# A change to a kernel

A Trainium2 kernel in Tile for eight cores. Each change is traced through the code before it is run; then its result is given, and at the end why.

## The inputs

From the reference program:

~~~python
D_MODEL = 1024
BATCH = 1
SEQ = 2048
DEPTH = 1
N_MIXERS = 4
BLOCK = 128
EPS = 1e-6
SB_HEADS = 16
SB_HEAD_DIM = D_MODEL // SB_HEADS
SB_WIDTH = SB_HEADS * SB_HEAD_DIM
GM_WIDTH = 2 * D_MODEL
GM_CHUNK = 128
GM_GROUPS = 16
CV_WIDTH = 2 * D_MODEL
CV_KERNEL = 31
FX_HEADS = 16
FX_HEAD_DIM = D_MODEL // FX_HEADS
FX_WIDTH = FX_HEADS * FX_HEAD_DIM
kernel_name = "hybrid_sb_gmlp_conv_fox_trunk"
_drawn_inputs = setup_float32
def setup_float32(seed: int = 0) -> dict:
    key = jax.random.key(0)
    ks = iter(jax.random.split(key, 32))
    nA, nB, nC, nD = _layer_counts()
    f32 = jnp.float32
    def nrm(shape, scale):
        return jax.random.normal(next(ks), shape, f32) * scale
    def gain(n, width):
        return 1.0 + nrm((n, width), 0.02)
    d_in = D_MODEL ** -0.5
    return {
        "x": nrm((BATCH, SEQ, D_MODEL), 1.0),
        "a_norm": gain(nA, D_MODEL),
        "a_w_in": nrm((nA, D_MODEL, 4 * SB_WIDTH), d_in),
        "a_w_out": nrm((nA, SB_WIDTH, D_MODEL), SB_WIDTH ** -0.5),
        "b_norm": gain(nB, D_MODEL),
        "b_w_in": nrm((nB, D_MODEL, 3 * GM_WIDTH), d_in),
        "b_v_ln_g": gain(nB, GM_WIDTH),
        "b_v_ln_b": nrm((nB, GM_WIDTH), 0.02),
        "b_w_s": nrm((nB, GM_GROUPS, GM_CHUNK, GM_CHUNK), GM_CHUNK ** -0.5),
        "b_b_s": 1.0 + nrm((nB, GM_GROUPS, GM_CHUNK), 0.1),
        "b_w_out": nrm((nB, GM_WIDTH, D_MODEL), GM_WIDTH ** -0.5),
        "c_norm": gain(nC, D_MODEL),
        "c_w_in": nrm((nC, D_MODEL, 3 * CV_WIDTH), d_in),
        "c_conv_w": nrm((nC, CV_KERNEL, CV_WIDTH), CV_KERNEL ** -0.5),
        "c_conv_b": nrm((nC, CV_WIDTH), 0.02),
        "c_ln_g": gain(nC, CV_WIDTH),
        "c_ln_b": nrm((nC, CV_WIDTH), 0.02),
        "c_w_out": nrm((nC, CV_WIDTH, D_MODEL), CV_WIDTH ** -0.5),
        "d_norm": gain(nD, D_MODEL),
        "d_w_in": nrm((nD, D_MODEL, 4 * FX_WIDTH + FX_HEADS), d_in),
        "d_b_f": 3.0 + nrm((nD, FX_HEADS), 0.5),
        "d_w_out": nrm((nD, FX_WIDTH, D_MODEL), FX_WIDTH ** -0.5),
        "final_norm": 1.0 + nrm((D_MODEL,), 0.02),
    }
def setup_float32(seed=0):
    import zlib
    import numpy as np
    out = dict(_drawn_inputs(seed))
    spreads = {}
    factors = {'a_norm': 4.658, 'final_norm': 2.825}
    for name, (base, spread) in spreads.items():
        noise = np.random.default_rng([zlib.crc32(name.encode()), seed]).standard_normal(out[name].shape)
        drawn = base * np.exp(spread * noise) if base else spread * noise
        out[name] = __import__('jax').numpy.asarray(drawn.astype(out[name].dtype))
    for name, factor in factors.items():
        out[name] = (out[name] * factor).astype(out[name].dtype)
    return out
def setup_inputs():
    return {k: jnp.asarray(v).astype(jnp.bfloat16) for k, v in setup_float32(0).items()}
~~~

## The kernel

This version passes the check below.

~~~python
from contextlib import ExitStack
from concourse import mybir
import concourse.bass as bass
from concourse.masks import make_identity
BF = mybir.dt.bfloat16
F32 = mybir.dt.float32
I32 = mybir.dt.int32
ACT = mybir.ActivationFunctionType
ALU = mybir.AluOpType
AX = mybir.AxisListType
ENG = mybir.EngineType
GR = [list(range(8))]
NC = 4
NEG = -1.0e30
TSTICK = 32.0
def input_shard_spec():
    return {}
def gather(tc, dst, src, pattern):
    with tc.collective(replica_groups=GR, shared_outs=[dst], sems=1) as cc:
        (r,) = cc.sems
        n = cc.remote_dma_broadcast_einops(dst, src, remote_sem=r, repeat=pattern)
        cc.wait_inc(r, n, acquire=[dst])
def alltoall(tc, dst, src, pattern):
    with tc.collective(replica_groups=GR, shared_outs=[dst], sems=1) as cc:
        (r,) = cc.sems
        n = cc.remote_dma_broadcast_einops(dst, src, remote_sem=r, rearrange=pattern)
        cc.wait_inc(r, n, acquire=[dst])
def kernel(tc, ins, outs):
    nc = tc.nc
    out = outs[0]
    x, a_norm, w_in, w_out, fnorm = ins["x"], ins["a_norm"], ins["a_w_in"], ins["a_w_out"], ins["final_norm"]
    pid = nc.sync.partition_id()
    with ExitStack() as es:
        cst = es.enter_context(tc.sbuf_pool(name="cst", bufs=1))
        wk = es.enter_context(tc.sbuf_pool(name="wk", bufs=2))
        psZ = es.enter_context(tc.psum_pool(name="psZ", bufs=1))
        psP = es.enter_context(tc.psum_pool(name="psP", bufs=3))
        psO = es.enter_context(tc.psum_pool(name="psO", bufs=1))
        psM = es.enter_context(tc.psum_pool(name="psM", bufs=1))
        def T(shape, dt, name):
            return cst.tile(shape, dt, name=name)
        x0 = [T([128, 1024], BF, f"x0{t}") for t in range(4)]
        for t in range(4):
            nc.sync.dma_start(out=x0[t][:], in_=x[0, 128 * t:128 * t + 128, :])
        an = T([8, 128], BF, "an")
        nc.scalar.dma_start(out=an[:], in_=a_norm[0, :].rearrange("(k p) -> k p", p=128))
        wt = {}
        for nm in "qkvg":
            wt[nm] = T([128, 8, 128], BF, "w" + nm)
        for nm in "qkgv":
            s = "qkvg".index(nm)
            nc.sync.dma_start(out=wt[nm][:], in_=w_in[0, :, bass.ds(pid * 128 + 1024 * s, 128)]
                              .rearrange("(k p) m -> p k m", p=128))
        xt = [T([128, 1024], BF, "xt0"), T([64, 1024], BF, "xt1")]
        for c in range(1, 4):
            p, a = (c - 1) // 2, (c - 1) % 2
            nc.sync.dma_start(out=xt[p][64 * a:64 * a + 64, :], in_=x[0, bass.ds(pid * 64 + 512 * c, 64), :])
        xr = T([128, NC, 512], BF, "xr")
        for h in range(2):
            for c in range(NC):
                nc.sync.dma_start(out=xr[64 * h:64 * h + 64, c, :],
                                  in_=x[0, bass.ds(pid * 64 + 512 * c, 64), 512 * h:512 * h + 512])
        wo = T([128, 8, 1024], BF, "wo")
        for k in range(0, 8, 2):
            nc.sync.dma_start(out=wo[:, k:k + 2, :], in_=w_out[0, 128 * k:128 * k + 256, :].rearrange("(k p) d -> p k d", p=128))
        fn = T([128, 512], BF, "fn")
        for h in range(2):
            nc.sync.dma_start(out=fn[64 * h:64 * h + 64, :],
                              in_=fnorm[512 * h:512 * h + 512].partition_broadcast(64))
        ident = T([128, 128], BF, "ident")
        make_identity(nc, ident[:])
        cst_half = T([128, 1], F32, "mhalf")
        nc.vector.memset(cst_half[:], -0.5)
        mask = T([128, 4, 64], BF, "mask")
        nc.vector.memset(mask[:], 0.0)
        for a in range(2):
            nc.gpsimd.affine_select(out=mask[64 * a:64 * a + 64], in_=mask[64 * a:64 * a + 64], pattern=[[0, 4], [1, 64]],
                                    compare_op=ALU.is_gt, fill=NEG, base=0, channel_multiplier=-1)
        negm = T([128, 64], BF, "negm")
        nc.vector.memset(negm[:], NEG)
        tri = [T([128, 128], BF, f"tri{a}") for a in range(2)]
        for a in range(2):
            nc.vector.memset(tri[a][:], -1.0)
            nc.gpsimd.affine_select(out=tri[a][:], in_=tri[a][:], pattern=[[-1, 128]], compare_op=ALU.is_gt,
                                    fill=0.0, base=0, channel_multiplier=1)
        nc.vector.memset(tri[0][64:128, 0:64], 0.0)
        nc.vector.memset(tri[0][0:64, 64:128], -1.0)
        nones = T([128, 128], BF, "nones")
        nc.vector.memset(nones[:], -1.0)
        pairs = T([128, 128], F32, "pairs")
        nc.gpsimd.memset(pairs[:], 0.0)
        for base in (0, 64, -64):
            nc.gpsimd.affine_select(out=pairs[:], in_=pairs[:], pattern=[[-1, 128]], compare_op=ALU.not_equal,
                                    fill=1.0, base=base, channel_multiplier=1)
        def rstd_of(ss, name, n=128):
            r = wk.tile([128, 1], F32, name=name + "_ms")
            nc.gpsimd.tensor_scalar(out=r[0:n], in0=ss, scalar1=1.0 / 1024, scalar2=1e-6, op0=ALU.mult, op1=ALU.add)
            q = wk.tile([128, 1], F32, name=name + "_rs")
            nc.gpsimd.tensor_tensor(out=q[0:n], in0=r[0:n], in1=cst_half[0:n], op=ALU.pow)
            return q
        gps_ = psM.tile([128, 8], BF, name="gps", tag="m")
        nc.tensor.transpose(gps_[:], an[:], ident[0:8, 0:8])
        gcol = T([128, 8, 1], BF, "gcol")
        nc.vector.tensor_copy(gcol[:, :, 0], gps_[:])
        gcolf = T([128, 8], F32, "gcolf")
        nc.vector.tensor_copy(gcolf[:], gps_[:])
        def norm_transposed(src, n):
            junk = wk.tile([128, 1024], BF, name="junk")
            ss = wk.tile([128, 1], F32, name="ss")
            nc.scalar.activation(out=junk[0:n], in_=src, func=ACT.Square, accum_out=ss[0:n])
            rs = rstd_of(ss[0:n], "n1", n)
            xn = wk.tile([128, 1024], BF, name="xn")
            nc.vector.tensor_scalar(out=xn[0:n], in0=src, scalar1=rs[0:n], scalar2=None, op0=ALU.mult)
            tp = psP.tile([128, 8, n], BF, name="tp", tag="pp")
            for k in range(8):
                nc.tensor.transpose(tp[:, k, :], xn[0:n, 128 * k:128 * k + 128], ident[0:n, 0:n])
            return tp
        xT = [None] * 4
        xT0 = T([128, 8, 512], BF, "xT0")
        def start0(t):
            tp = norm_transposed(x0[t][:], 128)
            nc.vector.tensor_tensor(out=xT0[:, 0:4, 128 * t:128 * t + 128], in0=tp[:, 0:4, :],
                                    in1=gcol[:, 0:4].to_broadcast([128, 4, 128]), op=ALU.mult)
            for k in range(4, 8):
                nc.scalar.activation(out=xT0[:, k, 128 * t:128 * t + 128], in_=tp[:, k, :], func=ACT.Copy,
                                     scale=gcolf[:, k:k + 1])
        def start1(p):
            n = 128 if p == 0 else 64
            tp = norm_transposed(xt[p][:], n)
            for a in range(n // 64):
                c = 1 + 2 * p + a
                src = T([128, 8, 64], BF, f"ags{c}")
                nc.vector.tensor_tensor(out=src[:], in0=tp[:, :, 64 * a:64 * a + 64],
                                        in1=gcol[:].to_broadcast([128, 8, 64]), op=ALU.mult)
                dst = T([128, 8, 8, 64], BF, f"xT{c}")
                gather(tc, dst[:], src[:], "R p k t -> S p R k t")
                xT[c] = dst
        def xcols(c, k):
            return xT0[:, k, :] if c == 0 else xT[c][:, :, k, :]
        flg = T([128, NC, 8], F32, "flg")
        st = [dict() for _ in range(NC)]
        def qk_proj(c):
            s = st[c]
            for nm in "qk":
                ps = psP.tile([128, 512], F32, name="pp" + nm, tag="pp")
                for k in range(8):
                    nc.tensor.matmul(ps[:], lhsT=wt[nm][:, k, :], rhs=xcols(c, k), start=(k == 0), stop=(k == 7))
                sb = T([128, 512], BF, f"{nm}T{c}")
                if nm == "q":
                    nc.vector.tensor_scalar(out=sb[:], in0=ps[:], scalar1=0.125, scalar2=None, op0=ALU.mult)
                else:
                    nc.scalar.activation(out=sb[:], in_=ps[:], func=ACT.Copy)
                s[nm] = sb
        def v_proj(c):
            s = st[c]
            ps = psP.tile([128, 4, 128], F32, name="ppv", tag="pp")
            for b in range(4):
                for k in range(8):
                    if c == 0:
                        nc.tensor.matmul(ps[:, b, :], lhsT=xT0[:, k, 128 * b:128 * b + 128], rhs=wt["v"][:, k, :],
                                         start=(k == 0), stop=(k == 7))
                    else:
                        for a in range(2):
                            nc.tensor.matmul(ps[64 * a:64 * a + 64, b, :], lhsT=xT[c][:, 2 * b + a, k, :], rhs=wt["v"][:, k, :],
                                             start=(k == 0), stop=(k == 7), skip_group_check=True)
            sb = T([128, 4, 128], BF, f"v{c}")
            nc.scalar.activation(out=sb[:], in_=ps[:], func=ACT.Copy, scale=0.5)
            s["v"] = sb
            vb = T([128, 4, 128], BF, f"vb{c}")
            nc.vector.tensor_copy(vb[0:64], sb[0:64])
            nc.vector.tensor_copy(vb[64:128, 1:4], sb[64:128, 0:3])
            if c == 0:
                nc.vector.memset(vb[64:128, 0], 0.0)
            else:
                nc.vector.tensor_copy(vb[64:128, 0], st[c - 1]["v"][64:128, 3])
            s["vb"] = vb
        def g_proj(c):
            s = st[c]
            ps = psP.tile([128, 512], F32, name="ppg", tag="pp")
            for k in range(8):
                nc.tensor.matmul(ps[:], lhsT=wt["g"][:, k, :], rhs=xcols(c, k), start=(k == 0), stop=(k == 7))
            th = wk.tile([128, 512], F32, name="th")
            nc.scalar.activation(out=th[:], in_=ps[:], func=ACT.Tanh, scale=0.5)
            sg = T([128, 512], F32, f"sg{c}")
            nc.vector.scalar_tensor_tensor(out=sg[:], in0=th[:], scalar=1.0, in1=ps[:], op0=ALU.add, op1=ALU.mult)
            s["sg"] = sg
        def par(ap, a):
            return ap.rearrange("p (b a t) -> p a b t", a=2, t=64)[:, a]
        def scores(c):
            s = st[c]
            Z = [psZ.tile([128, 512], F32, name=f"Z{h}") for h in range(2)]
            s["Z"] = Z
            def mm(h, a, cols, lhsT, rhs, first):
                nc.tensor.matmul(Z[h][64 * a:64 * a + 64, cols], lhsT=lhsT, rhs=rhs, start=first, stop=False, skip_group_check=True)
            hs = [slice(0, 64), slice(64, 128)]
            q, k = s["q"], s["k"]
            for i in range(4):
                for a in range(2):
                    j = 2 * i + a
                    cols = slice(64 * j, min(64 * j + 128, 512))
                    for h in range(2):
                        mm(h, a, cols, k[hs[h], 64 * j:64 * j + 64], q[hs[h], cols], i == 0)
            for h in range(2):
                cols = slice(0, 64)
                if c == 0:
                    mm(h, 1, cols, ident[hs[h], hs[h]], negm[hs[h], :], False)
                else:
                    mm(h, 1, cols, st[c - 1]["k"][hs[h], 448:512], q[hs[h], cols], False)
            for a in range(2):
                for h in range(2):
                    nc.tensor.matmul(par(Z[h][64 * a:64 * a + 64], a), lhsT=ident[hs[h], hs[h]], rhs=mask[hs[h]],
                                     start=False, stop=False, skip_group_check=True)
            s["sp"], s["sb"] = [], []
            for h in range(2):
                sp = wk.tile([128, 512], F32, name=f"sp{h}")
                nc.scalar.activation(out=sp[:], in_=Z[h][:], func=ACT.Softplus)
                sb = wk.tile([128, 512], BF, name=f"sb{h}")
                nc.vector.tensor_copy(sb[:], sp[:])
                s["sp"].append(sp)
                s["sb"].append(sb)
        def tris(c):
            s = st[c]
            s["w"] = []
            for h in range(2):
                for a in range(2):
                    nc.tensor.matmul(par(s["Z"][h], a), lhsT=tri[a][:], rhs=par(s["sb"][h], a),
                                     start=False, stop=True, skip_group_check=True)
            F = psM.tile([128, 8], F32, name="F", tag="m")
            for h in range(2):
                for b in range(4):
                    nc.tensor.matmul(F[:, 4 * h + b:4 * h + b + 1], lhsT=s["sb"][h][:, 128 * b:128 * b + 128], rhs=nones[:, 0:1],
                                     start=True, stop=True, skip_group_check=True)
            for h in range(2):
                lw = wk.tile([128, 512], F32, name=f"lw{h}")
                nc.vector.tensor_tensor(out=lw[:], in0=s["Z"][h][:], in1=s["sp"][h][:], op=ALU.subtract)
                w = wk.tile([128, 512], BF, name=f"w{h}")
                nc.scalar.activation(out=w[:], in_=lw[:], func=ACT.Exp)
                s["w"].append(w)
            nc.vector.tensor_copy(flg[:, c, :], F[:])
        def av(c):
            s = st[c]
            O = psO.tile([128, 512], F32, name="O")
            for j in range(8):
                for h in range(2):
                    hs = slice(64 * h, 64 * h + 64)
                    cs = slice(64 * j, 64 * j + 64)
                    vv = s["v"] if j % 2 else s["vb"]
                    nc.tensor.matmul(O[hs, cs], lhsT=vv[:, j // 2, hs], rhs=s["w"][h][:, cs], start=True, stop=True, skip_group_check=True)
            og = wk.tile([128, 512], BF, name="og")
            nc.vector.tensor_tensor(out=og[:], in0=O[:], in1=s["sg"][:], op=ALU.mult)
            oall = T([128, 8, 64], BF, f"oall{c}")
            alltoall(tc, oall[:], og[:], "R p (S f) -> S p R f")
            s["oall"] = oall
        def outp(c):
            s = st[c]
            Y = psM.tile([128, 512], F32, name="Y", tag="m")
            for k in range(8):
                for h in range(2):
                    nc.tensor.matmul(Y[64 * h:64 * h + 64, :], lhsT=s["oall"][:, k, :], rhs=wo[:, k, 512 * h:512 * h + 512],
                                     start=(k == 0), stop=(k == 7), skip_group_check=True)
            r = wk.tile([128, 512], F32, name="r")
            nc.vector.tensor_tensor(out=r[:], in0=Y[:], in1=xr[:, c, :], op=ALU.add)
            junk = wk.tile([128, 512], BF, name="junk2")
            ss = wk.tile([128, 1], F32, name="ss2")
            nc.scalar.activation(out=junk[:], in_=r[:], func=ACT.Square, accum_out=ss[:])
            s["r"], s["ss"] = r, ss
        def fin(c):
            s = st[c]
            pr = psM.tile([128, 1], F32, name="pr", tag="m")
            nc.tensor.matmul(pr[:], lhsT=pairs[:], rhs=s["ss"][:], start=True, stop=True)
            ms = wk.tile([128, 1], F32, name="ss3")
            nc.vector.tensor_copy(ms[:], pr[:])
            rs = rstd_of(ms[:], "n2")
            y = wk.tile([128, 512], BF, name="y")
            nc.vector.scalar_tensor_tensor(out=y[:], in0=s["r"][:], scalar=rs[:], in1=fn[:], op0=ALU.mult, op1=ALU.mult)
            big = T([128, 8, 512], BF, f"big{c}")
            gather(tc, big[:], y[:], "R p f -> S p R f")
            for h in range(2):
                nc.sync.dma_start(out=out[0, 512 * c:512 * c + 512, :].rearrange("(r t) (a f) -> a t r f", r=8, a=2)[h],
                                  in_=big[64 * h:64 * h + 64, :, :])
        with tc.manual_schedule(engines={ENG.PE, ENG.Activation, ENG.Pool}):
            for t in range(4):
                start0(t)
            qk_proj(0)
            start1(0)
            scores(0)
            g_proj(0)
            start1(1)
            v_proj(0)
            tris(0)
            qk_proj(1)
            av(0)
            scores(1)
            g_proj(1)
            v_proj(1)
            outp(0)
            tris(1)
            fin(0)
            qk_proj(2)
            av(1)
            scores(2)
            g_proj(2)
            v_proj(2)
            outp(1)
            tris(2)
            fin(1)
            qk_proj(3)
            av(2)
            scores(3)
            g_proj(3)
            v_proj(3)
            tris(3)
            outp(2)
            av(3)
            fin(2)
            outp(3)
            fin(3)
~~~

## The check

Each version is built for the chip and then run in the instruction-level simulator with its race detector on. The run must end, and the outputs must be finite and agree with the reference within bounds. A version can fail by a data race, a semaphore race, a deadlock, NaN or inf, wrong values, a read of memory that it has not written, or a refusal by the build. The simulator fills memory that was never written with NaN and refuses most reads of bytes that still belong to an earlier tile. Tile gives a tile its slot at its first write; tiles of one tag take their slots in the order in which the code first writes them, while other ready work may be reordered; a deadlock over slots is found when the kernel is built.

## Change 1, to the kernel above

~~~diff
--- before.py
+++ after.py
@@ -15,16 +15,6 @@
 TSTICK = 32.0
 def input_shard_spec():
     return {}
-def gather(tc, dst, src, pattern):
-    with tc.collective(replica_groups=GR, shared_outs=[dst], sems=1) as cc:
-        (r,) = cc.sems
-        n = cc.remote_dma_broadcast_einops(dst, src, remote_sem=r, repeat=pattern)
-        cc.wait_inc(r, n, acquire=[dst])
-def alltoall(tc, dst, src, pattern):
-    with tc.collective(replica_groups=GR, shared_outs=[dst], sems=1) as cc:
-        (r,) = cc.sems
-        n = cc.remote_dma_broadcast_einops(dst, src, remote_sem=r, rearrange=pattern)
-        cc.wait_inc(r, n, acquire=[dst])
 def kernel(tc, ins, outs):
     nc = tc.nc
     out = outs[0]
@@ -36,7 +26,7 @@
         psZ = es.enter_context(tc.psum_pool(name="psZ", bufs=1))
         psP = es.enter_context(tc.psum_pool(name="psP", bufs=3))
         psO = es.enter_context(tc.psum_pool(name="psO", bufs=1))
-        psM = es.enter_context(tc.psum_pool(name="psM", bufs=1))
+        psM = es.enter_context(tc.psum_pool(name="psM", bufs=2))
         def T(shape, dt, name):
             return cst.tile(shape, dt, name=name)
         x0 = [T([128, 1024], BF, f"x0{t}") for t in range(4)]
@@ -47,26 +37,31 @@
         wt = {}
         for nm in "qkvg":
             wt[nm] = T([128, 8, 128], BF, "w" + nm)
-        for nm in "qkgv":
+        def load_w(nm):
             s = "qkvg".index(nm)
             nc.sync.dma_start(out=wt[nm][:], in_=w_in[0, :, bass.ds(pid * 128 + 1024 * s, 128)]
                               .rearrange("(k p) m -> p k m", p=128))
+        load_w("q")
+        load_w("k")
         xt = [T([128, 1024], BF, "xt0"), T([64, 1024], BF, "xt1")]
         for c in range(1, 4):
             p, a = (c - 1) // 2, (c - 1) % 2
             nc.sync.dma_start(out=xt[p][64 * a:64 * a + 64, :], in_=x[0, bass.ds(pid * 64 + 512 * c, 64), :])
+        load_w("g")
+        load_w("v")
         xr = T([128, NC, 512], BF, "xr")
         for h in range(2):
             for c in range(NC):
                 nc.sync.dma_start(out=xr[64 * h:64 * h + 64, c, :],
                                   in_=x[0, bass.ds(pid * 64 + 512 * c, 64), 512 * h:512 * h + 512])
         wo = T([128, 8, 1024], BF, "wo")
-        for k in range(0, 8, 2):
-            nc.sync.dma_start(out=wo[:, k:k + 2, :], in_=w_out[0, 128 * k:128 * k + 256, :].rearrange("(k p) d -> p k d", p=128))
         fn = T([128, 512], BF, "fn")
-        for h in range(2):
-            nc.sync.dma_start(out=fn[64 * h:64 * h + 64, :],
-                              in_=fnorm[512 * h:512 * h + 512].partition_broadcast(64))
+        def late_loads():
+            for k in range(0, 8, 4):
+                nc.scalar.dma_start(out=wo[:, k:k + 4, :], in_=w_out[0, 128 * k:128 * k + 512, :].rearrange("(k p) d -> p k d", p=128))
+            for h in range(2):
+                nc.scalar.dma_start(out=fn[64 * h:64 * h + 64, :],
+                                    in_=fnorm[512 * h:512 * h + 512].partition_broadcast(64))
         ident = T([128, 128], BF, "ident")
         make_identity(nc, ident[:])
         cst_half = T([128, 1], F32, "mhalf")
@@ -92,11 +87,25 @@
         for base in (0, 64, -64):
             nc.gpsimd.affine_select(out=pairs[:], in_=pairs[:], pattern=[[-1, 128]], compare_op=ALU.not_equal,
                                     fill=1.0, base=base, channel_multiplier=1)
-        def rstd_of(ss, name, n=128):
-            r = wk.tile([128, 1], F32, name=name + "_ms")
+        onesf = T([128, 128], F32, "onesf")
+        nc.gpsimd.memset(onesf[:], 1.0)
+        wrm = T([128, 512], BF, "wrm")
+        nc.vector.memset(wrm[:], 1.0)
+        xT = [None] + [T([128, 8, 8, 64], BF, f"xT{c}") for c in range(1, 4)]
+        oall = [T([128, 8, 64], BF, f"oall{c}") for c in range(NC)]
+        big = [T([128, 8, 512], BF, f"big{c}") for c in range(NC)]
+        cc = es.enter_context(tc.collective(replica_groups=GR, sems=11,
+                                            shared_outs=[t[:] for t in xT[1:] + oall + big]))
+        sems = list(cc.sems)
+        def exchange(dst, src, **pat):
+            r = sems.pop()
+            n = cc.remote_dma_broadcast_einops(dst, src, remote_sem=r, **pat)
+            cc.wait_inc(r, n, acquire=[dst])
+        def rstd_of(ss, name, n=128, w=1):
+            r = wk.tile([128, w], F32, name=name + "_ms")
             nc.gpsimd.tensor_scalar(out=r[0:n], in0=ss, scalar1=1.0 / 1024, scalar2=1e-6, op0=ALU.mult, op1=ALU.add)
-            q = wk.tile([128, 1], F32, name=name + "_rs")
-            nc.gpsimd.tensor_tensor(out=q[0:n], in0=r[0:n], in1=cst_half[0:n], op=ALU.pow)
+            q = wk.tile([128, w], F32, name=name + "_rs")
+            nc.gpsimd.tensor_tensor(out=q[0:n], in0=r[0:n], in1=cst_half[0:n].to_broadcast([n, w]), op=ALU.pow)
             return q
         gps_ = psM.tile([128, 8], BF, name="gps", tag="m")
         nc.tensor.transpose(gps_[:], an[:], ident[0:8, 0:8])
@@ -115,15 +124,39 @@
             for k in range(8):
                 nc.tensor.transpose(tp[:, k, :], xn[0:n, 128 * k:128 * k + 128], ident[0:n, 0:n])
             return tp
-        xT = [None] * 4
         xT0 = T([128, 8, 512], BF, "xT0")
+        ss0 = T([128, 4], F32, "ss0")
+        rb0 = T([128, 512], F32, "rb0")
+        def warmup(n):
+            W = psO.tile([128, 512], F32, name="W", tag="O")
+            for _ in range(n):
+                nc.tensor.matmul(W[:], lhsT=wrm[:, 0:128], rhs=wrm[:], start=True, stop=True)
         def start0(t):
-            tp = norm_transposed(x0[t][:], 128)
-            nc.vector.tensor_tensor(out=xT0[:, 0:4, 128 * t:128 * t + 128], in0=tp[:, 0:4, :],
-                                    in1=gcol[:, 0:4].to_broadcast([128, 4, 128]), op=ALU.mult)
-            for k in range(4, 8):
-                nc.scalar.activation(out=xT0[:, k, 128 * t:128 * t + 128], in_=tp[:, k, :], func=ACT.Copy,
-                                     scale=gcolf[:, k:k + 1])
+            tp = psP.tile([128, 8, 128], BF, name="tp", tag="pp")
+            for k in range(8):
+                nc.tensor.transpose(tp[:, k, :], x0[t][:, 128 * k:128 * k + 128], ident[:])
+            cs = slice(128 * t, 128 * t + 128)
+            kd = 5
+            nc.vector.tensor_tensor(out=xT0[:, 0:kd, cs], in0=tp[:, 0:kd, :],
+                                    in1=gcol[:, 0:kd].to_broadcast([128, kd, 128]), op=ALU.mult)
+            for k in range(kd, 8):
+                nc.scalar.activation(out=xT0[:, k, cs], in_=tp[:, k, :], func=ACT.Copy, scale=gcolf[:, k:k + 1])
+            junk = wk.tile([128, 1024], BF, name="junk")
+            if t == 3:
+                nc.vector.scalar_tensor_tensor(out=junk[:], in0=x0[t][:], scalar=1.0, in1=x0[t][:], op0=ALU.mult, op1=ALU.mult,
+                                               accum_out=ss0[:, t:t + 1])
+            else:
+                nc.scalar.activation(out=junk[:], in_=x0[t][:], func=ACT.Square, accum_out=ss0[:, t:t + 1])
+        rs0 = [None]
+        def rstd0():
+            rs = rstd_of(ss0[:], "n0", w=4)
+            rs0[0] = rs
+            dg = wk.tile([128, 4, 128], F32, name="dg", bufs=1)
+            nc.vector.tensor_tensor(out=dg[:], in0=ident[:].rearrange("p (o m) -> p o m", o=1).to_broadcast([128, 4, 128]),
+                                    in1=rs[:].rearrange("p (t o) -> p t o", o=1).to_broadcast([128, 4, 128]), op=ALU.mult)
+            rb = psM.tile([128, 512], F32, name="rb", tag="m")
+            nc.tensor.matmul(rb[:], lhsT=onesf[:], rhs=dg[:].rearrange("p a b -> p (a b)"), start=True, stop=True)
+            nc.vector.tensor_copy(rb0[:], rb[:])
         def start1(p):
             n = 128 if p == 0 else 64
             tp = norm_transposed(xt[p][:], n)
@@ -132,9 +165,7 @@
                 src = T([128, 8, 64], BF, f"ags{c}")
                 nc.vector.tensor_tensor(out=src[:], in0=tp[:, :, 64 * a:64 * a + 64],
                                         in1=gcol[:].to_broadcast([128, 8, 64]), op=ALU.mult)
-                dst = T([128, 8, 8, 64], BF, f"xT{c}")
-                gather(tc, dst[:], src[:], "R p k t -> S p R k t")
-                xT[c] = dst
+                exchange(xT[c][:], src[:], repeat="R p k t -> S p R k t")
         def xcols(c, k):
             return xT0[:, k, :] if c == 0 else xT[c][:, :, k, :]
         flg = T([128, NC, 8], F32, "flg")
@@ -146,7 +177,10 @@
                 for k in range(8):
                     nc.tensor.matmul(ps[:], lhsT=wt[nm][:, k, :], rhs=xcols(c, k), start=(k == 0), stop=(k == 7))
                 sb = T([128, 512], BF, f"{nm}T{c}")
-                if nm == "q":
+                if c == 0:
+                    nc.vector.scalar_tensor_tensor(out=sb[:], in0=ps[:], scalar=0.125 if nm == "q" else 1.0, in1=rb0[:],
+                                                   op0=ALU.mult, op1=ALU.mult)
+                elif nm == "q":
                     nc.vector.tensor_scalar(out=sb[:], in0=ps[:], scalar1=0.125, scalar2=None, op0=ALU.mult)
                 else:
                     nc.scalar.activation(out=sb[:], in_=ps[:], func=ACT.Copy)
@@ -164,7 +198,12 @@
                             nc.tensor.matmul(ps[64 * a:64 * a + 64, b, :], lhsT=xT[c][:, 2 * b + a, k, :], rhs=wt["v"][:, k, :],
                                              start=(k == 0), stop=(k == 7), skip_group_check=True)
             sb = T([128, 4, 128], BF, f"v{c}")
-            nc.scalar.activation(out=sb[:], in_=ps[:], func=ACT.Copy, scale=0.5)
+            if c == 0:
+                for b in range(4):
+                    nc.vector.tensor_scalar(out=sb[:, b], in0=ps[:, b], scalar1=rs0[0][:, b:b + 1], scalar2=0.5,
+                                            op0=ALU.mult, op1=ALU.mult)
+            else:
+                nc.scalar.activation(out=sb[:], in_=ps[:], func=ACT.Copy, scale=0.5)
             s["v"] = sb
             vb = T([128, 4, 128], BF, f"vb{c}")
             nc.vector.tensor_copy(vb[0:64], sb[0:64])
@@ -179,10 +218,17 @@
             ps = psP.tile([128, 512], F32, name="ppg", tag="pp")
             for k in range(8):
                 nc.tensor.matmul(ps[:], lhsT=wt["g"][:, k, :], rhs=xcols(c, k), start=(k == 0), stop=(k == 7))
+            s["gps"] = ps
+            if c == 0:
+                gs = wk.tile([128, 512], F32, name="gs", bufs=1)
+                nc.vector.tensor_tensor(out=gs[:], in0=ps[:], in1=rb0[:], op=ALU.mult)
+                s["gps"] = gs
+        def g_gate(c):
+            s = st[c]
             th = wk.tile([128, 512], F32, name="th")
-            nc.scalar.activation(out=th[:], in_=ps[:], func=ACT.Tanh, scale=0.5)
+            nc.scalar.activation(out=th[:], in_=s["gps"][:], func=ACT.Tanh, scale=0.5)
             sg = T([128, 512], F32, f"sg{c}")
-            nc.vector.scalar_tensor_tensor(out=sg[:], in0=th[:], scalar=1.0, in1=ps[:], op0=ALU.add, op1=ALU.mult)
+            nc.vector.scalar_tensor_tensor(out=sg[:], in0=th[:], scalar=1.0, in1=s["gps"][:], op0=ALU.add, op1=ALU.mult)
             s["sg"] = sg
         def par(ap, a):
             return ap.rearrange("p (b a t) -> p a b t", a=2, t=64)[:, a]
@@ -246,17 +292,15 @@
                     cs = slice(64 * j, 64 * j + 64)
                     vv = s["v"] if j % 2 else s["vb"]
                     nc.tensor.matmul(O[hs, cs], lhsT=vv[:, j // 2, hs], rhs=s["w"][h][:, cs], start=True, stop=True, skip_group_check=True)
-            og = wk.tile([128, 512], BF, name="og")
+            og = T([128, 512], BF, f"og{c}")
             nc.vector.tensor_tensor(out=og[:], in0=O[:], in1=s["sg"][:], op=ALU.mult)
-            oall = T([128, 8, 64], BF, f"oall{c}")
-            alltoall(tc, oall[:], og[:], "R p (S f) -> S p R f")
-            s["oall"] = oall
+            exchange(oall[c][:], og[:], rearrange="R p (S f) -> S p R f")
         def outp(c):
             s = st[c]
             Y = psM.tile([128, 512], F32, name="Y", tag="m")
             for k in range(8):
                 for h in range(2):
-                    nc.tensor.matmul(Y[64 * h:64 * h + 64, :], lhsT=s["oall"][:, k, :], rhs=wo[:, k, 512 * h:512 * h + 512],
+                    nc.tensor.matmul(Y[64 * h:64 * h + 64, :], lhsT=oall[c][:, k, :], rhs=wo[:, k, 512 * h:512 * h + 512],
                                      start=(k == 0), stop=(k == 7), skip_group_check=True)
             r = wk.tile([128, 512], F32, name="r")
             nc.vector.tensor_tensor(out=r[:], in0=Y[:], in1=xr[:, c, :], op=ALU.add)
@@ -271,43 +315,49 @@
             ms = wk.tile([128, 1], F32, name="ss3")
             nc.vector.tensor_copy(ms[:], pr[:])
             rs = rstd_of(ms[:], "n2")
-            y = wk.tile([128, 512], BF, name="y")
+            y = T([128, 512], BF, f"y{c}")
             nc.vector.scalar_tensor_tensor(out=y[:], in0=s["r"][:], scalar=rs[:], in1=fn[:], op0=ALU.mult, op1=ALU.mult)
-            big = T([128, 8, 512], BF, f"big{c}")
-            gather(tc, big[:], y[:], "R p f -> S p R f")
+            exchange(big[c][:], y[:], repeat="R p f -> S p R f")
             for h in range(2):
                 nc.sync.dma_start(out=out[0, 512 * c:512 * c + 512, :].rearrange("(r t) (a f) -> a t r f", r=8, a=2)[h],
-                                  in_=big[64 * h:64 * h + 64, :, :])
+                                  in_=big[c][64 * h:64 * h + 64, :, :])
         with tc.manual_schedule(engines={ENG.PE, ENG.Activation, ENG.Pool}):
+            warmup(8)
             for t in range(4):
                 start0(t)
             qk_proj(0)
+            rstd0()
             start1(0)
+            start1(1)
+            g_proj(0)
             scores(0)
-            g_proj(0)
-            start1(1)
+            g_gate(0)
             v_proj(0)
             tris(0)
+            late_loads()
             qk_proj(1)
             av(0)
+            g_proj(1)
             scores(1)
-            g_proj(1)
+            g_gate(1)
             v_proj(1)
             outp(0)
             tris(1)
             fin(0)
             qk_proj(2)
             av(1)
+            g_proj(2)
             scores(2)
-            g_proj(2)
+            g_gate(2)
             v_proj(2)
             outp(1)
             tris(2)
             fin(1)
             qk_proj(3)
             av(2)
+            g_proj(3)
             scores(3)
-            g_proj(3)
+            g_gate(3)
             v_proj(3)
             tris(3)
             outp(2)
~~~

### Trace

1. The diff in order.
 - `gather` and `alltoall` are removed. Each opened its own collective with `sems=1`.
 - `psM` goes from `bufs=1` to `bufs=2`.
 - The weight loads are split around the `xt` loads. `wo` and `fn` move into `late_loads()` on the scalar queue.
 - `onesf` and `wrm` are new. `xT`, `oall` and `big` are allocated early, with one collective of `sems=11` and `exchange`.
 - `rstd_of` gains a width `w`.
 - `ss0`, `rb0`, `warmup` (tag "O") and `rstd0` are new. `start0` transposes raw `x0`.
 - `qk_proj`, `v_proj` and `g_proj` scale chunk 0 afterwards. `g_gate` is split off.
 - `og` and `y` become per-chunk tiles.
 - The calls are reordered.

2. Semaphore count: does `sems.pop()` ever run dry? `start1(0)` exchanges c=1 and c=2, and `start1(1)` exchanges c=3, which makes three. `av` adds four and `fin` adds four. The total is 11 against `sems=11`, so each exchange has its own semaphore, used once. The waits of the removed helpers come back as `cc.wait_inc(r, n, acquire=[dst])` in `exchange`. How the collective announces that the destinations are ready lies in lines not shown. Each destination is written by one exchange only and has no earlier contents that a remote write could destroy.

3. Source reuse: `og` and `y` were rotating `wk` tiles and are now `T([128, 512], BF, f"og{c}")` and `f"y{c}"`. A send that is still reading chunk 0 cannot be overwritten by chunk 2. `ags{c}` was already per chunk.

4. PSUM banks: `psZ` holds Z0 and Z1, so 2. `psP` holds 3, `psO` 1 (`W` with tag "O", and `O` by its own name) and `psM` 2. The sum is 8 of 8. The `tp` of [128, 8, 128] bf16 is 2048 bytes and `rb` of 512 fp32 is 2048 bytes, one bank each.

5. Slots of "pp": does the split of `g_proj` from `g_gate` starve the pool? For c=1 the order is q, k, g on "pp", then `scores(1)` without "pp", then `g_gate(1)`, which reads `s["gps"]`, then v. The v tile takes the fourth allocation, which reuses q's slot, and q's evacuation does not depend on v. For c=0 `gs` copies the bank out first. The middle trip c=2 is the same, and at c=3 v again follows `g_gate(3)`. No cycle appears. In `psM`, `gps` and then `rb` are the first two, with `F` third on the slot of `gps`, whose readers `gcol` and `gcolf` come early.

6. SBUF space, in KiB per partition. Inputs and weights (`x0`, `an`, `wt`, `xt`, `xr`, `wo`, `fn`) take about 41. Constants take about 4, `xT0`, `xT` and `ags` 35, q, k, v, vb and sg 24, `oall` and `big` 36, `og` and `y` 8, and `rb0` 2. The `wk` pool takes about 46, with `dg` and `gs` at 2 each. The total is near 196, and the Trainium skill's SBUF page leaves about 208 usable, so it fits by more than 5.

7. Operands: `cst_half[0:n].to_broadcast([n, w])` gives [128, 4] against `r` [128, 4] on Pool, all in SBUF. `v_proj` passes `rs0[0][:, b:b+1]`, fp32 [128, 1], with one PSUM tensor. The `qk_proj` evacuation has `ps` in PSUM and `rb0` in SBUF, so only one tensor input is from PSUM, which is what the skill's PSUM page allows VectorE. `dg` combines `ident` and `rs`, both starting at partition 0. The sum of squares for t=3 uses `scalar_tensor_tensor` with `accum_out`; whether it adds is the builder's definition, and the Trainium skill does not say.

8. Arithmetic of the deferred norm: `rb[p, 128 t + m]` is the sum over k of `ident[k, m] * rs[k, t]`, which is `rs[m, t]`. Column 128 t + m of `xT0` is token m of tile t, so the factor matches. In `v_proj`, row m of block b takes `rs[m, b]`. The gate uses `gs`, scaled before both the tanh and the product. The formulas agree with the earlier norm.

9. Who writes `rb0`, and when? The only write is `nc.vector.tensor_copy(rb0[:], rb[:])` inside `rstd0()`. The first reader is `qk_proj(0)`, whose c == 0 arm issues `scalar_tensor_tensor(out=sb[:], in0=ps[:], scalar=0.125 if nm == "q" else 1.0, in1=rb0[:], ...)`. The call list reads:
 `start0(t)` for t = 0 to 3, then `qk_proj(0)`, then `rstd0()`.
 So both reads, for q and for k, are traced before the write exists.

10. Could the scheduler still put the copy ahead? VectorE is not in the `engines` set of `manual_schedule`, so its instructions may be moved when ready. But Tile derives its dependencies from the order of tracing, through each tile's access history. At the first read of `rb0` that history is empty, so no read-after-write edge is made. The later copy gets a write-after-read edge behind the two reads instead. That edge fixes the wrong order: freedom of VectorE cannot turn it round.

11. Is there any initial fill of `rb0`? It is made by `rb0 = T([128, 512], F32, "rb0")` with no memset, and the tile gets its slot only at its first write. At the first trip (nm = "q") the operand is a tile with no written bytes, perhaps without a place. The second trip (nm = "k") is alike. If it ran on, NaN would enter `qT0` and `kT0`, but reading the unwritten bytes comes before any NaN output.

12. The other new names. `ss0` is fully written by the four `start0` calls before `rstd0`. `rs0[0]` is set by `rstd0` before `v_proj(0)`. `g_proj(0)` reads `rb0` after `rstd0`. `wrm` and `onesf` are filled before use. `wo` and `fn` are written by `late_loads()` after `tris(0)`, ahead of `outp(0)` and `fin(0)`. Only the two reads in `qk_proj(0)` come too early.

13. Weighing. Banks, semaphores, slots and formulas hold on the printed lines. The order `qk_proj(0)` before `rstd0()` makes a read of unwritten `rb0` certain on every schedule. The forecast is a read of memory never written. The lesser alternative is that the builder stops on the tile without a slot and reports it in another form.

Verdict before the run: it reads memory that it has not written, or goes out of bounds (chance of passing: 4 in 100).

### Result

The version read memory that it had not written, or went out of bounds.

~~~text
concourse.bass_interp.WorkerFailure: Worker process crashed during simulation: 1 (exit code 1), 2 (exit code 1), 3 (exit code 1), 4 (exit code 1), 5 (exit code 1), 6 (exit code 1), 7 (exit code 1), 8 (exit code 1)
Worker 1 raised RuntimeError: Attempt to read data for sbuf tensor rb0_212 (id: 45) accessed memory that's uninitialized
(The other workers' errors are in this exception's `raised`, and on stderr.)
~~~

## Trying a fix

Step 9 already found this fault. The `rb0_212` in the message, reported by Worker 1, is the tile `rb0`, whose only write stands in `rstd0()`, called after `qk_proj(0)`. The swap restores write before read; the later readers in `g_proj(0)` and `v_proj(0)` already follow `rstd0()`.

~~~diff
--- before.py
+++ after.py
@@ -326,6 +326,6 @@
             for t in range(4):
                 start0(t)
+            rstd0()
             qk_proj(0)
-            rstd0()
             start1(0)
             start1(1)
~~~

All four columns of `ss0` come from the `start0` calls, so `rstd0()` can run first and both q and k evacuations then wait for the copy into `rb0`. The order of the "m" and "pp" tiles, the banks and the 11 semaphores are unchanged, so no new slot cycle appears. The remaining risks are faults that the early stop hid, such as the meaning of `accum_out` on VectorE or the one long-lived collective. Chance of passing: 86 in 100.

The patched version passed the check.

The check accepts the patched version, which was not run on a chip. The fault is cured: the copy into `rb0` is traced before its readers, and the late factor, split loads and single collective stay. Of the two later readers that the try names, only `g_proj(0)` reads `rb0`; `v_proj(0)` takes its factor from `rs0[0]`, which `rstd0()` also sets. It gives up an overlap: PE is in `manual_schedule`, so the 16 projection matmuls of chunk 0 now stand behind the `rb` matmul, which waits for the factor they do not need.

## Why change 1 failed

The rule that decides the case is the check's: a version can fail by a read of memory that it has not written, and the text of the check states it.

Before the change these lines had no such reader. `start0` called `norm_transposed`, which computed its factor with `rstd_of` and applied it to `xn` before the transposes, so the evacuations in `qk_proj` needed no norm factor.

A chip would be harmed: by the code, chunk 0's q and k would be multiplied by whatever bytes lay in SBUF instead of the norm factor (not run).

The trace in hindsight. The forecast was right, and by the true cause. Step 9 decided it by comparing the call order with the only write; steps 10 and 11 closed the escapes, that the scheduler reorders the copy or that something fills the tile first. Both hold.

Recounted: 3 + 4 + 4 = 11 exchanges, 2 + 3 + 1 + 2 = 8 banks, about 196 KiB of SBUF.

Step 2 left the readiness signal to unseen lines, and step 7 left `accum_out` to the builder; the patched version keeps both, and the check accepted them. Step 13's alternative, that the builder stops on a tile without a slot, is settled: the build finished and the simulation stopped.

To carry over. When a scaling is deferred from an input to the evacuation of a matmul, check that the call which computes the factor is traced before every evacuation that reads it, the first chunk's included.
